# A change to a kernel

A Trainium2 kernel in raw Bass. Each change is traced through the code before it is run; then its result is given, and at the end why.

## The inputs

From the reference program:

~~~python
D_MODEL = 1024
BATCH = 1
SEQ = 512
DEPTH = 2
RET_HEADS = 4
RET_DK = 128
RET_DV = 128
RET_CHUNK = 128
ROPE_BASE = 10000.0
GDN_HEADS = 4
GDN_DK = 128
GDN_DV = 128
GDN_CHUNK = 64
SHORT_CONV = 4
RET_WIDTH = RET_HEADS * RET_DV
GDN_WIDTH = GDN_HEADS * GDN_DV
MIX0_OUT = RET_WIDTH + GDN_WIDTH
MIX0_SPLITS = (RET_HEADS * RET_DK, RET_HEADS * RET_DK, RET_WIDTH, RET_WIDTH,
               GDN_HEADS * GDN_DK, GDN_HEADS * GDN_DK, GDN_WIDTH, GDN_WIDTH,
               GDN_HEADS, GDN_HEADS)
MIX0_IN = sum(MIX0_SPLITS)
D_RNN = D_MODEL
LRU_BLOCKS = 8
LRU_BLOCK = D_RNN // LRU_BLOCKS
LRU_CONV = 4
LRU_C = 8.0
D_FF = ((8 * D_MODEL // 3 + 127) // 128) * 128
FFN_CONV = 3
EPS = 1e-6
N_EVEN = (DEPTH + 1) // 2
N_ODD = DEPTH // 2
HEAD_DIM = 64
SB_HEADS = 8
SWA_HEADS = 8
SWA_KV_HEADS = 2
WINDOW = 128
BLOCK = 128
D_FF_2 = 4 * D_MODEL
ROPE_THETA = 10000.0
NORM_EPS = 1e-6
N_BRANCHES = 2
SB_WIDTH = SB_HEADS * HEAD_DIM
SWA_Q_WIDTH = SWA_HEADS * HEAD_DIM
def setup_inputs(seed=0):
    out = dict(first_inputs(seed))
    for name, value in second_inputs(seed + 1).items():
        if name != "x":
            out[name + "_2"] = value
    return out
def setup_inputs(seed=0):
    import zlib
    import numpy as np
    out = dict(_drawn_inputs(seed))
    spreads = {}
    factors = {'gdn_out_gain': 4.845,
     'lru_b_a': 8.0,
     'lru_b_x': 8.0,
     'ffn_conv_b': 4.536,
     'mix_norm_g_2': 4.674,
     'q_norm_g_2': 8.0,
     'k_norm_g_2': 8.0,
     'sinks_2': 8.0}
    for name, (base, spread) in spreads.items():
        noise = np.random.default_rng([zlib.crc32(name.encode()), seed]).standard_normal(out[name].shape)
        drawn = base * np.exp(spread * noise) if base else spread * noise
        out[name] = __import__('jax').numpy.asarray(drawn.astype(out[name].dtype))
    for name, factor in factors.items():
        out[name] = (out[name] * factor).astype(out[name].dtype)
    return out
~~~

## The kernel

This version passes the check below. Parts that the changes do not touch are left out, as marked.

~~~python
import numpy as np
import concourse.bass as bass
import concourse.mybir as mybir
F32 = mybir.dt.float32
F32R = mybir.dt.float32r
BF16 = mybir.dt.bfloat16
ALU = mybir.AluOpType
ACT = mybir.ActivationFunctionType
AX = mybir.AxisListType
P = 128
T = 512
D = 1024
KT = D // P
TC = T // P
HEADS = 4
DK = 128
# ... lines 17 to 22 left out
LEVELS = 7
# ... lines 24 to 36 left out
    cols, at = {}, 0
# ... lines 38 to 83 left out
ORDER = unit_order()
UNIT = {name: n for n, name in enumerate(ORDER)}
N_UNITS = len(ORDER)
def unit_bank(name):
    kind, *at = name
# ... lines 89 to 95 stand in the diff
EARLY_Y, LATE_Y = (0, 1, 4, 5, 2, 6), (3, 7)
MIX_OUT_BLOCKS = [(m, kk) for m in range(KT) for kk in EARLY_Y] + [(m, kk) for m in range(KT) for kk in LATE_Y]
LATE_BANK = (0, 1, 5, 6, 2, 3, 4, 7)
BANK = {name: unit_bank(name) for name in ORDER}
for _layer in range(LAYERS2):
    for _n, _name in enumerate([_u for _pair in range(4) for _u in between_pairs(_layer, _pair)]):
        BANK[_name] = _n % 2
class Done:
    def __init__(self, sem, plan):
        self.sem, self.plan, self.n = sem, plan, 0
    def mark(self, *event):
        self.n += 1
        self.plan[event] = self.n
        return self.sem, 1
    def at(self, *event):
        return self.sem, self.plan.get(event, 1)
    def now(self):
        return self.sem, self.n
# ... lines 114 to 116 left out
    def mark(self):
        return self.sem, 1
    def at(self, u):
        return self.sem, u + 1
class Arena:
    def __init__(self, nc, name, base):
        self.nc, self.name, self.at = nc, name, base
    def take(self, name, shape, dt=F32):
        size = int(np.prod(shape[1:])) * (2 if dt == BF16 else 4)
        t = self.nc.alloc_sbuf_tensor_at(f"{name}_{self.name}", shape, dt, offset=self.at)
        self.at += -(-size // 32) * 32
        return t
class Kernel:
    def __init__(self, nc, plans, wstream, w_vec, w_con, xT, out):
        self.nc = nc
        self.wstream, self.w_vec, self.w_con, self.xT, self.out = wstream, w_vec, w_con, xT, out
# ... lines 133 to 138 stand in the diff
        self.raw_full = [nc.alloc_semaphore(f"raw_full{s}") for s in range(RAW)]
        self.x_loaded = [nc.alloc_semaphore(f"x_loaded{n}") for n in range(X_PARTS)]
        self.vec_loaded = nc.alloc_semaphore("vec_loaded")
        self.small_loaded = nc.alloc_semaphore("small_loaded")
        self.mix_loaded = nc.alloc_semaphore("mix_loaded")
        self.decay_loaded = nc.alloc_semaphore("decay_loaded")
        self.att_loaded = nc.alloc_semaphore("att_loaded")
        self.out_stored = nc.alloc_semaphore("out_stored")
# ... lines 147 to 156 left out
        self.y_hi = sbuf("y_hi", [P, KT, T], F32R)
# ... lines 158 to 162 left out
        self.sq2 = sbuf("sq", [P, 2, T])
        self.sq = self.sq2[:, 0, :]
        self.eps_col = sbuf("eps_col", [P, 1])
        self.rstd = sbuf("rstd", [P, T])
        self.scale = sbuf("scale", [P, T])
        self.base = arena.at
        self.lru_g = Arena(nc, "k", gates_at).take("lru_g", [P, KT, T])
        self.bank = [nc.alloc_psum_tensor(f"bank{b}", [P, T], F32) for b in range(8)]
        self.ident, self.ones, self.halves = (self.con[:, CON[n][0]:CON[n][0] + P] for n in ("ident", "ones", "halves"))
    def vcol(self, name, i=0, n=1):
        at = VEC[name] + i
        return self.vec[:, at:at + n]
    def const(self, name):
        at, w = CON[name]
        return self.w_con[:, at:at + w]
def mixer_memory(k):
    take = Arena(k.nc, "mix", k.base).take
    k.cos128, k.sin128, k.decay = take("cos", [P, T]), take("sin", [P, T]), take("decay", [P, T])
    k.tri_le, k.levels = take("tri_le", [P, P]), take("levels", [P, LEVELS, P])
    k.col = {n: take(n, [P, HEADS, TC]) for n in ("beta", "g", "gc", "egl", "tail", "kscale")}
    k.t8 = [take(f"t8{i}", [P, TC, HEADS]) for i in range(3)]
    k.neg_a = take("neg_a", [P, HEADS])
# ... lines 185 to 193 stand in the diff
    k.state, k.vnew = take("state", [P, P]), take("vnew", [P, P])
    k.mix_lands = [k.mpad[1][:, 3:], k.mpad[0][:, 3:], k.mpad[2][:, 3:], k.gate_d[:]]
    k.mix_lands += [k.land_r[n][:] for n in (2, 0, 1, 3)]
def ffn_memory(k, arena):
    return ([arena.take(f"fpad{j}", [P, T + 2]) for j in range(2)], [arena.take(f"cv{j}", [P, T]) for j in range(2)])
def lru_memory(k):
    take = Arena(k.nc, "lru", k.base).take
# ... lines 201 to 207 left out
    take = arena.take
# ... lines 209 to 216 left out
    arena.at = shared
# ... lines 218 to 223 left out
    k.rot = Arena(k.nc, "att", k.ssum_at).take("rot", [P, T])
# ... lines 225 to 227 left out
    arena.at = shared
    k.g_t = take("g_t", [P, 2, 2, T])
    k.m_hi, k.m_lo = take("m_hi", [P, KT, T], F32R), take("m_lo", [P, KT, T], F32R)
    arena.at = shared
# ... lines 232 to 237 left out
class Fill:
    def __init__(self, units, piece):
        self.units, self.piece, self.at = list(units), piece, 0
    def part(self, n=1):
        for _ in range(n):
            if self.at < PARTS * len(self.units):
                n_unit, at = divmod(self.at, PARTS)
                self.piece(n_unit, self.units[n_unit], at)
# ... lines 246 to 253 stand in the diff
    for _, j in order:
        next(tasks[j][0], None)
    for steps, *_ in tasks:
        assert next(steps, None) is None
# ... lines 258 to 261 left out
def filling(fill, parts):
    for _ in range(parts - 1):
        fill.part()
# ... lines 265 to 270 left out
    b, at = [(2, 0), (3, 0), (4, 0), (3, T - P)][j]
# ... lines 272 to 276 left out
def ch(x, c):
    return x[:, c * P:c * P + P]
def by_tile(x):
    return x[:].rearrange("p (c i) -> p c i", c=TC)
def pe_program(k):
    pe, bank = k.nc.tensor, k.bank
    act_done, dve_done, unit_done, lo_done = k.act_done, k.dve_done, k.unit_done, k.lo_done
    mark = k.pe_done.mark
# ... lines 285 to 288 left out
        pe.matmul(dst, wh, rh, start=start, stop=False)
        pe.matmul(dst, wh, rl, start=False, stop=False)
        return pe.matmul(dst, wl, rh, start=False, stop=stop)
    def blocks(u, b, ks, xh, xl, K, made=None):
# ... lines 293 to 297 left out
        for kk in ks:
            if made:
                pe.wait_ge(*dve_done.at(*made(kk)))
# ... lines 301 to 317 left out
    def sum_squares(dst, src, stage):
        pe.wait_ge(*dve_done.at("ssum", stage, KT - 1))
        pe.matmul(dst, k.ones, src[:], start=True, stop=True).then_inc(*mark("norm", stage))
# ... lines 321 to 323 left out
    for kk in range(KT):
        pe.wait_ge(*dve_done.at("x", "mix", kk))
# ... lines 326 to 331 left out
    def fill_piece(n, name, at):
        u = UNIT[name]
        blocks(u, BANK[name], range(2 * at, 2 * at + 2), k.x_hi, k.x_lo, KT)
        if at == PARTS - 1:
            emptied[BANK[name]] = (dve_done, ("fill", u))
    first = Fill([("mix", 0, n) for n in range(2, 8)], fill_piece)
    first.part(4)
    pe.wait_ge(*dve_done.at("ba"))
    for c in range(TC):
        mm = pe.transpose(ch(bank[3], c), ch(k.mrot, c), k.ident)
    mm.then_inc(*mark("ba_t"))
    first.part(8)
    pe.wait_ge(k.mix_loaded, 64)
    pe.wait_ge(*dve_done.at("g"))
    g2 = k.col["g"][:].rearrange("p h c -> p (h c)")
# ... lines 347 to 392 stand in the diff
                             3: dve_done.at("pj", hd, 0)}[j])
                if j == 0:
# ... lines 395 to 400 stand in the diff
                mm = pe.matmul(ch(bank[6], c), ch(k.xs, c), ch(k.invT, c), start=True, stop=True)
# ... lines 402 to 415 stand in the diff
        pe.wait_ge(*dve_done.at("invT", hd, LEVELS - 1))
        for c in range(TC):
            pe.matmul(ch(bank[4], c), ch(k.invT, c), ch(k.expg, c), start=True, stop=True)
            mm = pe.matmul(ch(bank[5], c), ch(k.kb, c), ch(k.invT, c), start=True, stop=True)
        mm.then_inc(*mark("uw", hd))
        pe.wait_ge(*dve_done.at("pj", hd, 3))
        for j in range(TC):
            mm = pe.matmul(bank[2][:, j * P:T], k.vt_r[:, j, :], k.pj[:, KEY_AT[j]:KEY_AT[j] + T - j * P],
                           start=j == 0, stop=j == TC - 1)
        mm.then_inc(*mark("ret", hd))
        for c in range(TC):
# ... lines 427 to 440 stand in the diff
    def mix_out_piece(n, name, at):
        u = UNIT[name]
        m, third = divmod(n * PARTS + at, 3)
        b = m % 2
# ... lines 445 to 449 left out
        for i in range(2):
            kk = EARLY_Y[2 * third + i]
            pe.wait_ge(*dve_done.at("mix_y", kk))
# ... lines 453 to 460 left out
    for hd in range(HEADS):
# ... lines 462 to 469 left out
    for four in range(2):
        u = UNIT["mix_out", 6 + four]
        pe.wait_ge(*lo_done.at(u))
        for i, kk in enumerate(LATE_Y):
            pe.wait_ge(*dve_done.at("mix_y", kk))
# ... lines 475 to 510 left out
    for half, between, after in ((0, ("lru_x", 5), [("lru_x", 6), ("lru_x", 7), ("lru_gate", 0)]),
                                 (1, ("lru_gate", 1), [("lru_gate", m) for m in range(2, LRU_TILES)])):
# ... lines 513 to 524 left out
        at = (layer, pair)
# ... lines 526 to 571 left out
        at = (layer, m)
# ... lines 573 to 664 left out
def act_program(k):
    act, bank, vcol = k.nc.scalar, k.bank, k.vcol
    pe_done, act_done, dve_done, unit_done = k.pe_done, k.act_done, k.dve_done, k.unit_done
    hi_done, mark, now = k.hi_done, act_done.mark, act_done.now
# ... lines 669 to 677 left out
    def ln_exp_tables():
        act.preload_act_table_set("natural_log_exp_and_others")
    def inverse_root(dst, src, scale, *event):
        act.activation(dst, src, ACT.Ln, scale=scale, bias=k.eps_col[:]).then_inc(*mark())
        act.wait_ge(*now())
        act.activation(dst, dst, ACT.Exp, scale=-0.5).then_inc(*mark(*event))
# ... lines 684 to 687 left out
    def next_x(stage, m, gain, both_gains=False):
# ... lines 689 to 691 left out
        act.activation(k.sq2[:, m % 2, :], k.h[:, m, :], ACT.Square).then_inc(*mark("h_sq", stage, m))
        if both_gains:
            if m >= 1:
                act.wait_ge(*dve_done.at("ssum2", stage, m - 1))
            act.activation(k.rstd[:], k.h[:, m, :], ACT.Square,
                           scale=vcol("norm_final", m)).then_inc(*mark("h_sq2", stage, m))
# ... lines 698 to 708 left out
    act.dma_start(k.cos128[:], k.const("cos128")).then_inc(k.mix_loaded, 16)
    act.dma_start(k.sin128[:], k.const("sin128")).then_inc(k.mix_loaded, 16)
    act.dma_start(k.tri_le[:], k.const("tri_le")).then_inc(k.mix_loaded, 16)
    act.dma_start(k.levels[:], k.const("levels")).then_inc(k.mix_loaded, 16)
# ... lines 713 to 731 left out
    ln_exp_tables()
# ... lines 733 to 735 left out
    act.activation(k.t8[1][:], k.t8[1][:], ACT.Exp, scale=-1.0).then_inc(*mark())
    act.wait_ge(*now())
    act.activation(k.t8[1][:], k.t8[1][:], ACT.Ln, bias=1.0).then_inc(*mark())
    act.activation(k.neg_a[:], vcol("a_log", 0, HEADS), ACT.Exp).then_inc(*mark("neg_a"))
    first.part(8)
    act.wait_ge(*dve_done.at("tail"))
    act.activation(k.col["egl"][:], bank[7][:, 0:HEADS * TC].rearrange("p (h c) -> p h c", h=HEADS),
# ... lines 743 to 790 stand in the diff
        for c in range(TC):
            fill.part()
# ... lines 793 to 807 stand in the diff
        mixer_head(hd, Fill(more, fill_piece))
    for m in range(KT):
        if m % 4 == 3:
            act.wait_ge(*unit_done.at(UNIT["mix_out", 6 + m // 4]))
            w_split()
        act.wait_ge(*dve_done.at("mix_added", m))
        next_x(("ffn", 0), m, vcol("norm_ffn", m))
    def conv_ffn(layer, next_stage, next_gain, next_at):
        norm(("ffn", layer))
        pad, cv = k.ffn_mem[layer]
        for first, n in FF_GROUPS:
            for i in range(first, first + n):
                for j in range(2):
# ... lines 821 to 826 left out
                    act.activation(cv[j][:], pad[j][:, 2:], ACT.Identity, scale=vcol("ffn_conv", m * 3 + layer * 132 + 2),
                                   bias=vcol("ffn_conv_b", m + layer * 44)).then_inc(*mark("tap", layer, i, j))
                    if j == 0:
                        act.wait_ge(*dve_done.at("conv", layer, i, 0))
                        act.activation(cv[0][:], cv[0][:], ACT.Silu).then_inc(*mark("silu", layer, i))
                act.wait_ge(*dve_done.at("hid", layer, i))
                act.activation(k.y_hi[:, i - first, :], cv[1][:], ACT.Copy).then_inc(*mark("ffn_y", layer, i))
# ... lines 834 to 837 left out
    act.activation(k.c8[:, 0, :], vcol("lru_lambda", 0, LRU_TILES), ACT.Abs).then_inc(*mark())
    act.wait_ge(*now())
    act.activation(k.c8[:, 0, :], k.c8[:, 0, :], ACT.Exp, scale=-1.0).then_inc(*mark())
    act.wait_ge(*now())
    act.activation(k.c8[:, 0, :], k.c8[:, 0, :], ACT.Ln, bias=1.0).then_inc(*mark("lam_log"))
    def lru_x(m):
# ... lines 844 to 847 left out
        act.activation(k.xr[:, m, :], k.lpad[j][:, 3:], ACT.Identity, scale=vcol("lru_conv", m * 4 + 3),
                       bias=vcol("lru_conv_b", m)).then_inc(*mark("lru_tap", m))
        act.wait_ge(*dve_done.at("lru_conv", m))
        act.activation(k.y_hi[:, m, :], k.xr[:, m, :], ACT.Copy).then_inc(*mark("lru_xr", m))
# ... lines 852 to 870 left out
    def lru_decay(first):
        act.wait_ge(*dve_done.at("c8"))
        for m in range(first, first + 2):
# ... lines 874 to 879 left out
            act.activation(k.th[:, j, :], k.rr[:, m % 4, :], ACT.Tanh,
                           scale=k.c8[:, 0, m:m + 1]).then_inc(*mark("lru_tanh", m))
# ... lines 882 to 924 left out
    for dst, name in ((k.negs[:, 0, :], "neg_tri"), (k.negs[:, 1, :], "neg_ones"), (k.masks[:, 0:P], "sb_mask"),
                      (k.masks[:, P:4 * P], "swa_mask"), (k.cos64[:], "cos64"), (k.sin64[:], "sin64")):
# ... lines 927 to 935 left out
        at = (layer, pair)
# ... lines 937 to 964 left out
        at = (layer, m)
# ... lines 966 to 1047 left out
def dve_program(k):
    dve, bank, vcol = k.nc.vector, k.bank, k.vcol
    pe_done, act_done, dve_done, unit_done = k.pe_done, k.act_done, k.dve_done, k.unit_done
    mark, now = dve_done.mark, dve_done.now
    def w_low():
# ... lines 1053 to 1056 left out
        dve.tensor_tensor(k.w_lo[:, u % SPLIT, :], k.raw[:, u % RAW, :], k.w_hi[:, u % SPLIT, :].bitcast(F32),
                          ALU.subtract).then_inc(*k.lo_done.mark())
        k.next_lo += 1
    def next_x(stage, m, gain, both_gains=False):
        dve.wait_ge(*act_done.at("x_hi", stage, m))
        dve.scalar_tensor_tensor(k.x_lo[:, m, :], k.h[:, m, :], gain, k.x_hi[:, m, :].bitcast(F32), ALU.mult,
                                 ALU.subtract).then_inc(*mark("x", stage, m))
        dve.wait_ge(*act_done.at("h_sq", stage, m))
        if m == 0:
            dve.tensor_copy(k.ssum[:], k.sq2[:, 0, :]).then_inc(*mark("ssum", stage, m))
        else:
            dve.wait_ge(*dve_done.at("ssum", stage, m - 1))
            dve.tensor_tensor(k.ssum[:], k.ssum[:], k.sq2[:, m % 2, :], ALU.add).then_inc(*mark("ssum", stage, m))
        if both_gains:
            dve.wait_ge(*act_done.at("h_sq2", stage, m))
            if m == 0:
                dve.tensor_copy(k.ssum2[:], k.rstd[:]).then_inc(*mark("ssum2", stage, m))
            else:
                dve.tensor_tensor(k.ssum2[:], k.ssum2[:], k.rstd[:], ALU.add).then_inc(*mark("ssum2", stage, m))
    def norm(stage):
        dve.wait_ge(*act_done.at("scale", stage))
    def scaled(dst, src, *event):
        return dve.tensor_tensor(dst, src, k.scale[:], ALU.mult).then_inc(*mark(*event))
    def down(units, stage=None, gain=None, gain_at=0, both_gains=False):
        for m, name in enumerate(units):
            u = UNIT[name]
            dve.wait_ge(*unit_done.at(u))
            dve.tensor_tensor(k.h[:, m, :], k.h[:, m, :], bank[BANK[name]][:], ALU.add).then_inc(*mark("added", u))
            w_low()
            if stage:
                next_x(stage, m, k.both_gains[:, m:m + 1] if both_gains else vcol(gain, gain_at + m), both_gains)
    dve.memset(k.eps_col[:], EPS).then_inc(*mark("eps"))
    dve.wait_ge(k.vec_loaded, 16)
    for m in range(KT):
# ... lines 1091 to 1093 left out
        next_x("mix", m, vcol("norm_mix", m))
    norm("mix")
    for j in range(3):
        dve.memset(k.mpad[j][:, 0:3], 0.0).then_inc(*mark())
    def fill_piece(n, name, at):
# ... lines 1099 to 1104 stand in the diff
            dve.wait_ge(*pe_done.at("vr_t", hd - 1))
        if hd > 0 and n in (5, 6):
            dve.wait_ge(*pe_done.at("score", hd - 1, 3))
        dve.wait_ge(*unit_done.at(u))
        scaled(k.mix_lands[n], bank[BANK[name]][:], "fill", u)
        w_low()
    dve.wait_ge(*unit_done.at(UNIT["ba",]))
    scaled(k.mrot[:], bank[BANK["ba",]][:], "ba")
    w_low()
    begun = Fill([("mix", 0, n) for n in range(2)], fill_piece)
    begun.rest()
    first = Fill([("mix", 0, n) for n in range(2, 8)], fill_piece)
    first.part(4)
    dve.wait_ge(*act_done.at("beta"))
    for c in range(TC):
        dve.tensor_tensor(k.t8[0][:, c, :], ch(bank[3], c)[:, HEADS:2 * HEADS], vcol("dt_bias", 0, HEADS),
                          ALU.add).then_inc(*mark("dt"))
    dve.wait_ge(*act_done.at("neg_a"))
    dve.scalar_tensor_tensor(k.t8[2][:], k.t8[0][:], 0.0, k.t8[1][:], ALU.max, ALU.add).then_inc(*mark())
# ... lines 1124 to 1129 left out
    gc_ps = bank[6][:, 0:HEADS * TC].rearrange("p (h c) -> p h c", h=HEADS)
    dve.wait_ge(*pe_done.at("g_sums"))
    dve.tensor_copy(k.col["gc"][:], gc_ps).then_inc(*mark())
    dve.wait_ge(*now())
    dve.tensor_tensor(k.col["tail"][:], gl_ps, k.col["gc"][:], ALU.subtract).then_inc(*mark("tail"))
    dve.wait_ge(*act_done.at("tail"))
    dve.tensor_tensor(k.col["kscale"][:], k.col["kscale"][:], k.col["beta"][:], ALU.mult).then_inc(*mark())
    first.rest()
    dve.wait_ge(k.mix_loaded, 64)
    def scaled_tiles(dst, src, name, hd, *event):
        for c in range(TC):
            dve.tensor_scalar(ch(dst, c), src if src.shape[-1] == P else ch(src, c), k.col[name][:, hd, c:c + 1], None,
# ... lines 1142 to 1189 stand in the diff
                n = T - j * P
                dve.wait_ge(*pe_done.at("score", hd, j))
                dve.wait_ge(k.decay_loaded, 16 * (hd + 1))
                dve.tensor_tensor(k.pj[:, KEY_AT[j]:KEY_AT[j] + n], bank[(2, 3, 5, 2)[j]][:, 0:n], k.decay[:, 0:n],
                                  ALU.mult).then_inc(*mark("pj", hd, j))
            if lev == 1:
                dve.wait_ge(*pe_done.at("qk", hd))
                dve.tensor_tensor(k.dec[:], bank[5][:], k.dec[:], ALU.mult).then_inc(*mark("attn", hd))
# ... lines 1198 to 1241 stand in the diff
        dve.wait_ge(*act_done.at("o_root", hd))
        dve.scalar_tensor_tensor(us[:], bank[7][:], vcol("gdn_gain"), k.rstd[:], ALU.mult, ALU.mult).then_inc(*mark())
        dve.wait_ge(*now())
        dve.tensor_tensor(us[:], us[:], k.mg[:], ALU.mult).then_inc(*mark("o", hd))
        dve.wait_ge(*act_done.at("mix_y", hd + HEADS))
        dve.tensor_tensor(k.y_lo[:, hd + HEADS, :], us[:], k.y_hi[:, hd + HEADS, :].bitcast(F32),
                          ALU.subtract).then_inc(*mark("mix_y", hd + HEADS))
        fill.rest()
    def mix_out_piece(n, name, at):
        m, third = divmod(n * PARTS + at, 3)
        if third == 2:
            dve.wait_ge(*(unit_done.at(UNIT[name]) if at == PARTS - 1 else pe_done.at("mix_begun", m)))
            dve.tensor_tensor(k.h[:, m, :], k.h[:, m, :], bank[m % 2][:], ALU.add).then_inc(*mark("mix_begun", m))
        if at == PARTS - 1:
            w_low()
    for hd in range(HEADS):
# ... lines 1258 to 1261 left out
    for m in range(KT):
# ... lines 1263 to 1265 left out
        dve.tensor_tensor(k.h[:, m, :], k.h[:, m, :], bank[LATE_BANK[m]][:], ALU.add).then_inc(*mark("mix_added", m))
# ... lines 1267 to 1269 left out
    def conv_ffn(layer, next_stage, next_gain, next_at):
# ... lines 1271 to 1274 left out
        for first, n in FF_GROUPS:
            for i in range(first, first + n):
                for j in range(2):
# ... lines 1278 to 1281 left out
                    w0 = m * 3 + layer * 132
                    dve.wait_ge(*act_done.at("tap", layer, i, j))
                    for s in range(2):
                        dve.wait_ge(*now())
                        dve.scalar_tensor_tensor(cv[j][:], pad[j][:, s:s + T], vcol("ffn_conv", w0 + s), cv[j][:],
                                                 ALU.mult, ALU.add).then_inc(*mark("conv", layer, i, j))
                dve.wait_ge(*act_done.at("silu", layer, i))
# ... lines 1289 to 1392 left out
    for kk in range(KT):
# ... lines 1394 to 1396 left out
        at = (layer, pair)
# ... lines 1398 to 1421 left out
    def rope(dst, rot):
        for a in range(0, P, 64):
            lo, hi = slice(a, a + 32), slice(a + 32, a + 64)
            dve.wait_ge(*now())
            dve.tensor_tensor(rot[lo, :], dst[hi, :], k.sin64[hi, :], ALU.mult).then_inc(*mark())
            dve.wait_ge(*now())
            dve.tensor_tensor(rot[hi, :], dst[lo, :], k.sin64[lo, :], ALU.mult).then_inc(*mark())
        dve.wait_ge(*now())
        dve.tensor_tensor(dst[:], dst[:], k.cos64[:], ALU.mult).then_inc(*mark())
        dve.wait_ge(*now())
        return dve.tensor_tensor(dst[:], dst[:], rot[:], ALU.add)
    def window(layer, m):
        at = (layer, m)
# ... lines 1435 to 1468 left out
    def attention(layer):
        def fill_piece(n, name, at):
# ... lines 1471 to 1473 left out
            if name[0] == "merge":
                dst, factor = k.gates[:, name[2], name[3], :], 1.0
            elif name[0] == "kv":
                dst, factor = (k.wk, k.wo)[name[2]], 1.0
            else:
                dst, factor = k.lands[name[3]], 0.125 if name[3] == 0 else 1.0
# ... lines 1480 to 1493 left out
        rope(k.wk, k.rot).then_inc(*mark())
# ... lines 1495 to 1499 left out
    def merge(layer):
        for m in range(KT):
# ... lines 1502 to 1513 left out
            dve.tensor_tensor(g[:, 0, :], g[:, 0, :], g[:, 1, :], ALU.add).then_inc(*mark("merged", layer, m))
            w_low()
            dve.wait_ge(*act_done.at("merged_hi", layer, m))
            dve.tensor_tensor(k.m_lo[:, m, :], g[:, 0, :], k.m_hi[:, m, :].bitcast(F32),
                              ALU.subtract).then_inc(*mark("merged_lo", layer, m))
    for layer in range(LAYERS2):
# ... lines 1520 to 1523 left out
        for g in range(MLP_GROUPS):
            for i in range(KT):
# ... lines 1526 to 1531 left out
                dve.tensor_tensor(k.y_lo[:, i, :], k.rel[:, j, :], k.y_hi[:, i, :].bitcast(F32),
                                  ALU.subtract).then_inc(*mark("mlp_y", layer, g, i))
# ... lines 1534 to 1538 left out
def sp_program(k):
    sp = k.nc.sync
    for u in range(N_UNITS):
        if u == 3:
            sp.wait_ge(k.x_loaded[X_PARTS - 1], 16)
# ... lines 1544 to 1553 stand in the diff
def build(scratch, nc, *args):
    plans = {}
    copies = [scratch.dram_tensor(f"scratch{n}", a.shape, F32, kind="ExternalInput").ap() for n, a in enumerate(args)]
    emit(scratch, plans, *copies)
    emit(nc, plans, *args)
# ... lines 1559 to 1567 left out
    for hd in range(HEADS):
# ... lines 1569 to 1615 left out
def pack_vectors(a):
# ... lines 1617 to 1619 left out
    def taps(x):
        return x.reshape(x.shape[0], -1, P).transpose(2, 1, 0).reshape(P, -1)
# ... lines 1622 to 1639 left out
def constants():
# ... lines 1641 to 1644 left out
    lev = []
# ... lines 1646 to 1662 left out
    for hd in range(HEADS):
# ... lines 1664 to 1685 left out
~~~

## The check

Each version is built for the chip and then run in the instruction-level simulator with its race detector on. The run must end, and the outputs must be finite and agree with the reference within bounds. A version can fail by a data race, a semaphore race, a deadlock, NaN or inf, wrong values, a read of memory that it has not written, or a refusal by the build. The simulator fills memory that was never written with NaN and refuses most reads of bytes that still belong to an earlier tile.

## Change 1, to the kernel above

~~~diff
--- before.py
+++ after.py
@@ -89,7 +89,7 @@
     if kind == "ba":
         return 2
     if kind == "mix" and at[0] == 0:
-        return (0, 1, 4, 5, 0, 1, 4, 0)[at[1]]
+        return (0, 1, 4)[at[1] % 3]
     if kind in ("mix", "merge", "pair", "kv"):
         return at[-1] % 2
     return (2 * at[1] + at[2] if kind == "up" else at[-1]) % 4
@@ -133,6 +133,7 @@
         self.pe_done = Done(nc.alloc_semaphore("pe_done"), plans.setdefault("pe", {}))
         self.act_done = Done(nc.alloc_semaphore("act_done"), plans.setdefault("act", {}))
         self.dve_done = Done(nc.alloc_semaphore("dve_done"), plans.setdefault("dve", {}))
+        self.pool_done = Done(nc.alloc_semaphore("pool_done"), plans.setdefault("pool", {}))
         self.unit_done = Numbered(nc.alloc_semaphore("unit_done"))
         self.hi_done = Numbered(nc.alloc_semaphore("hi_done"))
         self.lo_done = Numbered(nc.alloc_semaphore("lo_done"))
@@ -185,9 +186,12 @@
     k.mpad = [take(f"pad{j}", [P, T + 3]) for j in range(3)]
     k.gate_d = take("gate_d", [P, T])
     k.land_r = [take(f"land_r{j}", [P, T]) for j in range(4)]
-    k.mq, k.mk, k.mv, k.mg, k.mrot = [take(n, [P, T]) for n in ("q", "k", "v", "g", "rot")]
+    k.mq, k.mk, k.mv = [[take(f"{n}{j}", [P, T]) for j in range(2)] for n in ("q", "k", "v")]
     k.vt_r = take("vt_r", [P, TC, P])
     k.pj = take("pj", [P, KEYS])
+    k.mg, k.mrot, k.k_sq = [take(n, [P, T]) for n in ("g", "rot", "k_sq")]
+    k.q_sq = k.sq2[:, 1, :]
+    k.taps = [take("tap", [P, T])[:], k.pj[:, 0:T], k.pj[:, T:2 * T]]
     k.dec, k.decb, k.expg = [take(n, [P, T]) for n in ("dec", "decb", "expg")]
     k.um, k.xs, k.inv, k.invT = [take(n, [P, T]) for n in ("um", "xs", "inv", "invT")]
     k.kb, k.kt = [take(n, [P, T]) for n in ("kb", "kt")]
@@ -246,8 +250,9 @@
                 self.at += 1
     def rest(self):
         self.part(PARTS * len(self.units) - self.at)
+CONV_ORDER = (1, 0, 2)
 def head_shares(hd):
-    return (3, 3, 2, 2, 1) if hd + 1 < HEADS else (2, 2, 1, 1, 1)
+    return (3, 2, 2, 2, 1) if hd + 1 < HEADS else (2, 1, 1, 1, 1)
 def interleave(*tasks):
     order = sorted((first + (last - first) * (i + 1) / n, j)
                    for j, (_, n, first, last) in enumerate(tasks) for i in range(n))
@@ -347,46 +352,57 @@
     pe.matmul(bank[6][:, 0:HEADS * TC], k.tri_le[:], g2, start=True, stop=True)
     pe.matmul(bank[7][:, 0:HEADS * TC], k.ones, g2, start=True, stop=True).then_inc(*mark("g_sums"))
     first.rest()
+    def norm_sums(hd, which):
+        src, b = (k.k_sq[:], 7) if which == "k" else (k.q_sq, 5)
+        pe.wait_ge(*act_done.at(which + "_sq", hd))
+        pe.matmul(bank[b][:], k.ones, src, start=True, stop=True).then_inc(*mark(which + "_sum", hd))
+    pe.wait_ge(*act_done.at("tail"))
+    norm_sums(0, "k")
+    norm_sums(0, "q")
     def mixer_head(hd, fill):
-        share = head_shares(hd)
+        share, following = head_shares(hd), hd + 1 < HEADS
+        mk, mq, mv = k.mk[hd % 2], k.mq[hd % 2], k.mv[hd % 2]
         v_r, q_r, k_r = k.land_r[2], k.land_r[0], k.land_r[1]
+        pe.wait_ge(*act_done.at("q_root", hd))
         for c in range(TC):
             mm = pe.matmul(ch(bank[5], c), k.col["g"][:, hd, c:c + 1].to_broadcast([P, P]), k.tri_le[:], start=True, stop=True)
         mm.then_inc(*mark("g_cols", hd))
-        fill.part(share[0])
         pe.wait_ge(*act_done.at("beta"))
         for c in range(TC):
             mm = pe.matmul(ch(bank[6], c), k.col["beta"][:, hd, c:c + 1].to_broadcast([P, P]), k.ident, start=True, stop=True)
         mm.then_inc(*mark("beta_cols", hd))
-        pe.wait_ge(*act_done.at("k_sq", hd))
-        pe.matmul(bank[3][:], k.ones, k.mrot[:], start=True, stop=True).then_inc(*mark("k_sum", hd))
-        pe.wait_ge(*act_done.at("q_sq", hd))
-        pe.matmul(bank[7][:], k.ones, k.sq, start=True, stop=True).then_inc(*mark("q_sum", hd))
+        fill.part(share[0])
+        pe.wait_ge(*dve_done.at("k_unit", hd))
+        if hd > 0:
+            pe.wait_ge(*act_done.at("ret_root", hd - 1))
+            pe.wait_ge(*dve_done.at("state", hd - 1, TC))
+        for c in range(TC):
+            pe.matmul(ch(bank[4], c), ch(mk, c), ch(mk, c), start=True, stop=True)
+            mm = pe.transpose(ch(bank[3], c), ch(mk, c), k.ident)
+        mm.then_inc(*mark("kk", hd))
         pe.wait_ge(*dve_done.at("fill", UNIT["mix", hd, 4]))
+        if hd > 0:
+            pe.wait_ge(*act_done.at("o_root", hd - 1))
         for c in range(TC):
             mm = pe.transpose(ch(bank[2], c), ch(v_r, c), k.ident)
         mm.then_inc(*mark("vr_t", hd))
         fill.part(share[1])
-        fill.part(share[2])
-        pe.wait_ge(*dve_done.at("k_unit", hd))
+        pe.wait_ge(*dve_done.at("q_unit", hd))
+        pe.wait_ge(*act_done.at("expg", hd))
         for c in range(TC):
-            pe.matmul(ch(bank[4], c), ch(k.mk, c), ch(k.mk, c), start=True, stop=True)
-            mm = pe.transpose(ch(bank[3], c), ch(k.mk, c), k.ident)
-        mm.then_inc(*mark("kk", hd))
-        pe.wait_ge(*dve_done.at("q_unit", hd))
-        for c in range(TC):
-            mm = pe.matmul(ch(bank[5], c), ch(k.mk, c), ch(k.mq, c), start=True, stop=True)
+            mm = pe.matmul(ch(bank[5], c), ch(mk, c), ch(mq, c), start=True, stop=True)
         mm.then_inc(*mark("qk", hd))
         pe.wait_ge(*dve_done.at("um", hd, 0))
         for c in range(TC):
             mm = pe.transpose(ch(bank[6], c), ch(k.um, c), k.ident)
         mm.then_inc(*mark("um_t", hd))
+        fill.part(share[2])
         for lev in range(1, LEVELS):
+            pe.wait_ge(*k.pool_done.at("um", hd, lev))
             pe.wait_ge(*dve_done.at("inv", hd, lev - 1))
             for c in range(TC):
                 mm = pe.matmul(ch(bank[4], c), ch(k.um, c), ch(k.inv, c), start=True, stop=True)
             mm.then_inc(*mark("xs", hd, lev))
-            fill.part(share[3])
             for j in {4: (0,), 5: (1, 2), 6: (3,)}.get(lev, ()):
                 n = T - j * P
                 pe.wait_ge(*{0: dve_done.at("rope", hd), 1: dve_done.at("vb", hd), 2: dve_done.at("attn", hd),
@@ -395,6 +411,9 @@
                     pe.wait_ge(*act_done.at("vr_t", hd))
                 pe.matmul(bank[(2, 3, 5, 2)[j]][:, 0:n], k_r[:, j * P:j * P + P], q_r[:, j * P:T],
                           start=True, stop=True).then_inc(*mark("score", hd, j))
+            if following and lev == LEVELS - 1:
+                norm_sums(hd + 1, "k")
+            fill.part(share[3])
             pe.wait_ge(*act_done.at("xs", hd, lev))
             pe.wait_ge(*dve_done.at("invT", hd, lev - 1))
             for c in range(TC):
@@ -402,14 +421,14 @@
             mm.then_inc(*mark("invT", hd, lev))
             if lev < LEVELS - 1:
                 if lev == 1:
-                    pe.wait_ge(*act_done.at("q_root", hd))
+                    pe.wait_ge(*(dve_done.at("o", hd - 1) if hd > 0 else act_done.at("k_root", hd)))
                 for c in range(TC):
                     mm = pe.matmul(ch(bank[7], c), ch(k.invT, c), ch(k.xs, c), start=True, stop=True)
                 mm.then_inc(*mark("inv", hd, lev))
             if lev == 2:
                 pe.wait_ge(*dve_done.at("kt", hd))
                 for c in range(TC):
-                    mm = pe.transpose(ch(bank[3], c), ch(k.mv, c), k.ident)
+                    mm = pe.transpose(ch(bank[3], c), ch(mv, c), k.ident)
                 mm.then_inc(*mark("v_t", hd))
             if lev < LEVELS - 1:
                 fill.part(share[4])
@@ -427,14 +446,19 @@
             fill.part()
             pe.wait_ge(*act_done.at("wt", hd))
             pe.wait_ge(*dve_done.at("state", hd, c))
-            pe.matmul(bank[6][:, 0:P], ch(k.mk, c), k.state[:], start=True, stop=True).then_inc(*mark("ws", hd, c))
+            pe.matmul(bank[6][:, 0:P], ch(mk, c), k.state[:], start=True, stop=True).then_inc(*mark("ws", hd, c))
+            if c == 0 and following:
+                pe.wait_ge(*act_done.at("k_root", hd + 1))
+            pe.matmul(ch(bank[7], c), k.state[:], ch(mq, c), start=True, stop=False)
             if c == 0:
+                if following:
+                    norm_sums(hd + 1, "q")
                 pe.wait_ge(*act_done.at("ret_sq", hd))
                 pe.matmul(bank[3][:], k.ones, k.sq, start=True, stop=True).then_inc(*mark("ret_sum", hd))
             pe.wait_ge(*dve_done.at("vnew", hd, c))
             pe.matmul(bank[4][:, 0:P], ch(k.kt, c), k.vnew[:], start=True, stop=True).then_inc(*mark("kv", hd, c))
-            pe.matmul(ch(bank[7], c), k.state[:], ch(k.mq, c), start=True, stop=False)
             pe.matmul(ch(bank[7], c), k.vnew[:], ch(k.dec, c), start=False, stop=True).then_inc(*mark("o", hd, c))
+        fill.part()
         pe.wait_ge(*act_done.at("o_sq", hd))
         pe.matmul(bank[2][:], k.ones, k.sq, start=True, stop=True).then_inc(*mark("o_sum", hd))
         fill.rest()
@@ -743,48 +767,71 @@
                    ACT.Exp).then_inc(*mark())
     act.activation(k.col["kscale"][:], k.col["gc"][:], ACT.Exp).then_inc(*mark())
     act.activation(k.col["tail"][:], k.col["tail"][:], ACT.Exp).then_inc(*mark("tail"))
+    def taps(hd, j):
+        dst, w0 = (k.mq, k.mk, k.mv)[j][hd % 2], hd * 4 + j * 16
+        act.wait_ge(*dve_done.at("fill", UNIT["mix", hd, CONV_ORDER.index(j)]))
+        if hd >= 2:
+            act.wait_ge(*dve_done.at("o", hd - 2))
+        if (hd, j) != (0, CONV_ORDER[0]):
+            act.wait_ge(*k.pool_done.at("conv", *((hd, 1) if j == 0 else (hd, 0) if j == 2 else (hd - 1, 2))))
+        act.activation(dst[:], k.mpad[j][:, 3:], ACT.Copy, scale=vcol("gdn_conv", w0 + 3)).then_inc(*mark())
+        for s in range(3):
+            act.activation(k.taps[s], k.mpad[j][:, s:s + T], ACT.Copy,
+                           scale=vcol("gdn_conv", w0 + s)).then_inc(*mark("taps", hd, j))
+    def silu(hd, which):
+        j, x = {"q": (0, k.mq), "k": (1, k.mk), "v": (2, k.mv)}[which]
+        x = x[hd % 2][:]
+        act.wait_ge(*k.pool_done.at("conv", hd, j))
+        act.activation(x, x, ACT.Silu).then_inc(*mark("silu", hd, which))
+        if which != "v":
+            act.wait_ge(*now())
+            act.activation(k.k_sq[:] if which == "k" else k.q_sq, x, ACT.Square).then_inc(*mark(which + "_sq", hd))
+    def norm_root(hd, which):
+        dst, b = (k.k_sq[:], 7) if which == "k" else (k.q_sq, 5)
+        act.wait_ge(*pe_done.at(which + "_sum", hd))
+        inverse_root(dst, bank[b][:], 1.0, which + "_root", hd)
+    for j in CONV_ORDER:
+        taps(0, j)
+    for which in "kqv":
+        silu(0, which)
+    ln_exp_tables()
     first.rest()
+    for which in "kq":
+        norm_root(0, which)
     def mixer_head(hd, fill):
-        share = head_shares(hd)
+        share, following = head_shares(hd), hd + 1 < HEADS
         if hd > 0:
             act.wait_ge(*dve_done.at("pj", hd - 1, 3))
         at = CON["ret_decay"][0] + hd * T
         act.dma_start(k.decay[:], k.w_con[:, at:at + T]).then_inc(k.decay_loaded, 16)
-        ln_exp_tables()
         act.wait_ge(*dve_done.at("dec_log", hd))
         act.activation(k.dec[:], k.dec[:], ACT.Exp).then_inc(*mark("dec", hd))
         act.activation(k.expg[:], bank[5][:], ACT.Exp).then_inc(*mark("expg", hd))
         fill.part(share[0])
-        act.wait_ge(*dve_done.at("conv", hd, 1))
-        act.activation(k.mk[:], k.mk[:], ACT.Silu).then_inc(*mark())
-        act.wait_ge(*now())
-        act.activation(k.mrot[:], k.mk[:], ACT.Square).then_inc(*mark("k_sq", hd))
-        act.wait_ge(*dve_done.at("conv", hd, 0))
-        act.activation(k.mq[:], k.mq[:], ACT.Silu).then_inc(*mark())
-        act.wait_ge(*now())
-        act.activation(k.sq, k.mq[:], ACT.Square).then_inc(*mark("q_sq", hd))
-        act.wait_ge(*dve_done.at("conv", hd, 2))
-        act.activation(k.mv[:], k.mv[:], ACT.Silu).then_inc(*mark("v", hd))
+        act.wait_ge(*dve_done.at("fill", UNIT["mix", hd, 7]))
         act.activation(k.mg[:], k.gate_d[:], ACT.Silu).then_inc(*mark("gate", hd))
         act.activation(k.land_r[3][:], k.land_r[3][:], ACT.Silu).then_inc(*mark("gate_r", hd))
-        fill.part(share[1])
-        ln_exp_tables()
-        act.wait_ge(*pe_done.at("k_sum", hd))
-        inverse_root(k.rstd[:], bank[3][:], 1.0, "k_root", hd)
-        act.wait_ge(*pe_done.at("q_sum", hd))
-        inverse_root(k.sq, bank[7][:], 1.0, "q_root", hd)
         act.wait_ge(*pe_done.at("vr_t", hd))
         act.activation(k.vt_r[:], by_tile(bank[2]), ACT.Copy).then_inc(*mark("vr_t", hd))
+        fill.part(share[1])
         fill.part(share[2])
         for lev in range(1, LEVELS):
             act.wait_ge(*pe_done.at("xs", hd, lev))
             act.activation(k.xs[:], bank[4][:], ACT.Copy).then_inc(*mark("xs", hd, lev))
             fill.part(share[3])
+            if following and lev < 4:
+                taps(hd + 1, CONV_ORDER[lev - 1])
+            if following and lev in (3, 4, 5):
+                silu(hd + 1, "kqv"[lev - 3])
+            if lev == 5:
+                ln_exp_tables()
+            if following and lev == LEVELS - 1:
+                norm_root(hd + 1, "k")
             if lev < LEVELS - 1:
                 fill.part(share[4])
         act.wait_ge(*pe_done.at("uw", hd))
-        act.activation(k.mv[:], bank[4][:], ACT.Copy).then_inc(*mark("us", hd))
-        act.activation(k.mk[:], bank[5][:], ACT.Copy).then_inc(*mark("wt", hd))
+        act.activation(k.mv[hd % 2][:], bank[4][:], ACT.Copy).then_inc(*mark("us", hd))
+        act.activation(k.mk[hd % 2][:], bank[5][:], ACT.Copy).then_inc(*mark("wt", hd))
         act.wait_ge(*pe_done.at("ret", hd))
         act.activation(k.mrot[:], bank[2][:], ACT.Copy).then_inc(*mark("ret", hd))
         act.activation(k.sq, bank[2][:], ACT.Square).then_inc(*mark("ret_sq", hd))
@@ -793,15 +840,18 @@
             if c == 0:
                 act.wait_ge(*pe_done.at("ret_sum", hd))
                 inverse_root(k.rstd[:], bank[3][:], 1.0 / DK, "ret_root", hd)
+                if following:
+                    norm_root(hd + 1, "q")
             if c == TC - 1:
                 act.wait_ge(*dve_done.at("ret", hd))
                 act.activation(k.y_hi[:, hd, :], k.mrot[:], ACT.Copy).then_inc(*mark("mix_y", hd))
+        fill.part()
         act.wait_ge(*pe_done.at("o", hd, TC - 1))
         act.activation(k.sq, bank[7][:], ACT.Square).then_inc(*mark("o_sq", hd))
         act.wait_ge(*pe_done.at("o_sum", hd))
         inverse_root(k.rstd[:], bank[2][:], 1.0 / DK, "o_root", hd)
         act.wait_ge(*dve_done.at("o", hd))
-        act.activation(k.y_hi[:, hd + HEADS, :], k.mv[:], ACT.Copy).then_inc(*mark("mix_y", hd + HEADS))
+        act.activation(k.y_hi[:, hd + HEADS, :], k.mv[hd % 2][:], ACT.Copy).then_inc(*mark("mix_y", hd + HEADS))
         fill.rest()
     for hd in range(HEADS):
         more = [("mix", hd + 1, n) for n in range(8)] if hd + 1 < HEADS else [("mix_out", n) for n in range(6)]
@@ -1099,6 +1149,8 @@
         if at < PARTS - 1:
             return
         u, hd, n = UNIT[name], name[1], name[2]
+        if hd > 0 and n < 3:
+            dve.wait_ge(*act_done.at("taps", hd - 1, CONV_ORDER[n]))
         if hd > 0 and n == 3:
             dve.wait_ge(*act_done.at("gate", hd - 1))
         if hd > 0 and n == 4:
@@ -1142,48 +1194,52 @@
                               ALU.mult).then_inc(*mark(*event))
     def every_tile(x):
         return x.to_broadcast([P, TC, P])
+    def norm_unit(hd, which):
+        dve.wait_ge(*act_done.at(which + "_root", hd))
+        if which == "k":
+            x = k.mk[hd % 2][:]
+            dve.tensor_tensor(x, x, k.k_sq[:], ALU.mult).then_inc(*mark("k_unit", hd))
+        else:
+            x = k.mq[hd % 2][:]
+            dve.scalar_tensor_tensor(x, x, DK ** -0.5, k.q_sq, ALU.mult, ALU.mult).then_inc(*mark("q_unit", hd))
+    norm_unit(0, "k")
+    norm_unit(0, "q")
+    def rope(x, rot, hd):
+        dve.wait_ge(*now())
+        dve.tensor_tensor(rot[0:64, :], x[64:128, :], k.sin128[64:128, :], ALU.mult).then_inc(*mark())
+        dve.wait_ge(*now())
+        dve.tensor_tensor(rot[64:128, :], x[0:64, :], k.sin128[0:64, :], ALU.mult).then_inc(*mark())
+        dve.wait_ge(*now())
+        dve.tensor_tensor(x[:], x[:], k.cos128[:], ALU.mult).then_inc(*mark())
+        dve.wait_ge(*now())
+        dve.tensor_tensor(x[:], x[:], rot[:], ALU.add).then_inc(*mark("rope", hd))
     def mixer_head(hd, fill):
-        share = head_shares(hd)
+        share, following = head_shares(hd), hd + 1 < HEADS
+        mk, mq, us = k.mk[hd % 2], k.mq[hd % 2], k.mv[hd % 2]
         q_r, k_r, g_r = k.land_r[0], k.land_r[1], k.land_r[3]
-        for j, dst in ((1, k.mk), (0, k.mq), (2, k.mv)):
-            w0 = hd * 4 + j * 16
-            dve.tensor_scalar(dst[:], k.mpad[j][:, 3:], vcol("gdn_conv", w0 + 3), None, ALU.mult).then_inc(*mark())
-            for s in range(3):
-                dve.wait_ge(*now())
-                dve.scalar_tensor_tensor(dst[:], k.mpad[j][:, s:s + T], vcol("gdn_conv", w0 + s), dst[:], ALU.mult,
-                                         ALU.add).then_inc(*mark("conv", hd, j))
-            if j == 1:
-                dve.wait_ge(*pe_done.at("g_cols", hd))
-                for c in range(TC):
-                    dve.tensor_scalar(ch(k.dec, c), ch(bank[5], c), k.col["gc"][:, hd, c:c + 1], 0.0, ALU.subtract,
-                                      ALU.min).then_inc(*mark("dec_log", hd))
-                fill.part(share[0])
-        fill.part(share[1])
-        dve.wait_ge(*act_done.at("expg", hd))
+        big_u, um, inv, invT, rot = k.decb, k.um, k.inv, k.invT, k.mrot
+        dve.wait_ge(*pe_done.at("g_cols", hd))
+        for c in range(TC):
+            dve.tensor_scalar(ch(k.dec, c), ch(bank[5], c), k.col["gc"][:, hd, c:c + 1], 0.0, ALU.subtract,
+                              ALU.min).then_inc(*mark("dec_log", hd))
+        fill.part(share[0])
+        dve.wait_ge(*act_done.at("dec", hd))
         dve.wait_ge(*pe_done.at("beta_cols", hd))
-        dve.tensor_tensor(k.decb[:], k.dec[:], bank[6][:], ALU.mult).then_inc(*mark())
+        dve.tensor_tensor(big_u[:], k.dec[:], bank[6][:], ALU.mult).then_inc(*mark())
         dve.wait_ge(*now())
         dve.tensor_tensor(by_tile(k.dec), by_tile(k.dec), every_tile(k.tri_le[:, None, :]), ALU.mult).then_inc(*mark())
-        dve.wait_ge(*act_done.at("k_root", hd))
-        dve.tensor_tensor(k.mk[:], k.mk[:], k.rstd[:], ALU.mult).then_inc(*mark("k_unit", hd))
-        dve.wait_ge(*act_done.at("q_root", hd))
-        dve.scalar_tensor_tensor(k.mq[:], k.mq[:], DK ** -0.5, k.sq, ALU.mult, ALU.mult).then_inc(*mark("q_unit", hd))
-        fill.part(share[2])
-        big_u, um, inv, invT = k.decb, k.um, k.inv, k.invT
-        def level(n):
-            return every_tile(k.levels[:, n:n + 1, :])
         dve.wait_ge(*pe_done.at("kk", hd))
-        dve.tensor_tensor(big_u[:], bank[4][:], k.decb[:], ALU.mult).then_inc(*mark())
+        dve.tensor_tensor(big_u[:], bank[4][:], big_u[:], ALU.mult).then_inc(*mark())
         dve.wait_ge(*now())
-        dve.tensor_tensor(by_tile(um), by_tile(big_u), level(0), ALU.mult).then_inc(*mark("um", hd, 0))
+        dve.tensor_tensor(by_tile(um), by_tile(big_u), every_tile(k.levels[:, 0:1, :]), ALU.mult).then_inc(*mark("um", hd, 0))
         dve.wait_ge(*now())
         dve.tensor_tensor(by_tile(invT), every_tile(k.ident[:, None, :]), by_tile(um),
                           ALU.subtract).then_inc(*mark("invT", hd, 0))
+        fill.part(share[1])
         dve.wait_ge(*pe_done.at("um_t", hd))
-        dve.wait_ge(*dve_done.at("invT", hd, 0))
-        dve.tensor_tensor(by_tile(um), by_tile(big_u), level(1), ALU.mult).then_inc(*mark())
         dve.tensor_tensor(by_tile(inv), every_tile(k.ident[:, None, :]), by_tile(bank[6]),
                           ALU.subtract).then_inc(*mark("inv", hd, 0))
+        fill.part(share[2])
         for lev in range(1, LEVELS):
             fill.part(share[3])
             for j in {4: (0,), 5: (1, 2), 6: (3,)}.get(lev, ()):
@@ -1198,44 +1254,39 @@
                 scaled_tiles(k.kb, bank[3][:], "kscale", hd)
                 scaled_tiles(k.kt, bank[3][:], "tail", hd, "kt", hd)
             if lev < LEVELS - 1:
-                dve.wait_ge(*act_done.at("xs", hd, lev))
-                dve.tensor_tensor(by_tile(um), by_tile(big_u), level(lev + 1), ALU.mult).then_inc(*mark())
                 dve.wait_ge(*pe_done.at("inv", hd, lev))
                 dve.tensor_tensor(inv[:], inv[:], bank[7][:], ALU.subtract).then_inc(*mark("inv", hd, lev))
-            dve.wait_ge(*pe_done.at("invT" if lev == LEVELS - 1 else "inv", hd, lev))
+            dve.wait_ge(*pe_done.at("invT", hd, lev))
             dve.tensor_tensor(invT[:], invT[:], bank[6][:], ALU.subtract).then_inc(*mark("invT", hd, lev))
             if lev in (2, 3):
-                rot, x = k.mrot, (q_r, k_r)[lev - 2]
-                dve.wait_ge(*now())
-                dve.tensor_tensor(rot[0:64, :], x[64:128, :], k.sin128[64:128, :], ALU.mult).then_inc(*mark())
-                dve.wait_ge(*now())
-                dve.tensor_tensor(rot[64:128, :], x[0:64, :], k.sin128[0:64, :], ALU.mult).then_inc(*mark())
-                dve.wait_ge(*now())
-                dve.tensor_tensor(x[:], x[:], k.cos128[:], ALU.mult).then_inc(*mark())
-                dve.wait_ge(*now())
-                dve.tensor_tensor(x[:], x[:], rot[:], ALU.add).then_inc(*mark("rope", hd))
+                rope((q_r, k_r)[lev - 2], rot, hd)
             if lev == 4:
                 dve.wait_ge(*pe_done.at("v_t", hd))
-                dve.tensor_tensor(k.mq[:], k.mq[:], k.expg[:], ALU.mult).then_inc(*mark())
+                dve.tensor_tensor(mq[:], mq[:], k.expg[:], ALU.mult).then_inc(*mark())
                 dve.wait_ge(*now())
                 scaled_tiles(k.expg, bank[3][:], "beta", hd, "vb", hd)
             if lev < LEVELS - 1:
                 fill.part(share[4])
         dve.memset(k.state[:], 0.0).then_inc(*mark("state", hd, 0))
-        us, rot = k.mv, k.mrot
         for c in range(TC):
-            fill.part()
+            dve.wait_ge(*act_done.at("us", hd))
             dve.wait_ge(*pe_done.at("ws", hd, c))
             dve.tensor_tensor(k.vnew[:], ch(us, c), bank[6][:, 0:P], ALU.subtract).then_inc(*mark("vnew", hd, c))
-            dve.wait_ge(*pe_done.at("o", hd, c))
+            dve.wait_ge(*pe_done.at("kv", hd, c))
             dve.scalar_tensor_tensor(k.state[:], k.state[:], k.col["egl"][:, hd, c:c + 1], bank[4][:, 0:P], ALU.mult,
                                      ALU.add).then_inc(*mark("state", hd, c + 1))
+            if c == 0 and following:
+                norm_unit(hd + 1, "k")
             if c == 1:
                 dve.wait_ge(*act_done.at("ret_root", hd))
                 dve.tensor_tensor(rot[:], rot[:], k.rstd[:], ALU.mult).then_inc(*mark("ret_scaled", hd))
             if c == 2:
                 dve.wait_ge(*dve_done.at("ret_scaled", hd))
                 dve.tensor_tensor(rot[:], rot[:], g_r[:], ALU.mult).then_inc(*mark("ret", hd))
+            if c == 3 and following:
+                norm_unit(hd + 1, "q")
+            fill.part()
+        fill.part()
         dve.wait_ge(*act_done.at("mix_y", hd))
         dve.tensor_tensor(k.y_lo[:, hd, :], rot[:], k.y_hi[:, hd, :].bitcast(F32),
                           ALU.subtract).then_inc(*mark("mix_y", hd))
@@ -1544,10 +1595,33 @@
         if u >= RAW:
             sp.wait_ge(*k.lo_done.at(u - RAW))
         sp.dma_start(k.raw[:, u % RAW, :], k.wstream[u]).then_inc(k.raw_full[u % RAW], 16)
+def pool_program(k):
+    pool, pe_done, dve_done, mark, now = k.nc.gpsimd, k.pe_done, k.dve_done, k.pool_done.mark, k.pool_done.now
+    def conv(hd, j):
+        dst = (k.mq, k.mk, k.mv)[j][hd % 2]
+        pool.wait_ge(*k.act_done.at("taps", hd, j))
+        for s in range(3):
+            pool.wait_ge(*now())
+            pool.tensor_tensor(dst[:], dst[:], k.taps[s], ALU.add).then_inc(*mark("conv", hd, j))
+    def mask(hd, lev):
+        pool.wait_ge(*(pe_done.at("xs", hd, lev - 1) if lev > 1 else pe_done.at("um_t", hd)))
+        if lev == 1:
+            pool.wait_ge(*dve_done.at("invT", hd, 0))
+        pool.tensor_tensor(by_tile(k.um), by_tile(k.decb), k.levels[:, lev:lev + 1, :].to_broadcast([P, TC, P]),
+                           ALU.mult).then_inc(*mark("um", hd, lev))
+    for j in CONV_ORDER:
+        conv(0, j)
+    for hd in range(HEADS):
+        mask(hd, 1)
+        for lev in range(2, LEVELS):
+            mask(hd, lev)
+            if hd + 1 < HEADS and lev < 5:
+                conv(hd + 1, CONV_ORDER[lev - 2])
 def emit(nc, plans, *args):
     k = Kernel(nc, plans, *args)
     memory(k)
     sp_program(k)
+    pool_program(k)
     pe_program(k)
     act_program(k)
     dve_program(k)
~~~

### Trace

1. Hunks in order.
 - `unit_bank`: layer-0 mix units rotate over banks 0, 1, 4.
 - New semaphore `pool_done`.
 - `mq`, `mk`, `mv` become pairs; new `k_sq`, `tap`; `q_sq` is `sq2[:, 1]`; `k.taps` is `[tap, pj[:, 0:T], pj[:, T:2 * T]]`.
 - `CONV_ORDER`; new `head_shares`.
 - PE: `norm_sums` on banks 7 and 5; kk, qk, score and state products moved; waits on `pool_done`.
 - ACT: `taps`, `silu`, `norm_root` run one head ahead.
 - DVE: the convolution and the masks of levels 1 to 6 leave; `norm_unit` added; the `vnew`/`state` waits change.
 - Pool: `conv` on `mq`/`mk`/`mv` and `taps`; `mask` from `decb` into `um`.

2. Bank rotation. Units 0..7 give 0, 1, 4, 0, 1, 4, 0, 1. Does bank 4 collide with kk or xs of a head? `mixer_head` fills carry `("mix", hd + 1, n)`, and for kind "mix" the test `at[0] == 0` selects layer 0 only. Later layers return `at[-1] % 2`. Bank 4 is used only by the first fill, before kk(0), which waits `k_unit` on DVE, issued after `first.rest()` there. Closed.

3. Operands. Pool works on `dst`, `k.taps[s]`, `um`, `decb` and `levels`, all taken from the SBUF arena, so the ban on GpSimd touching PSUM, as the Trainium skill's PSUM page states, is respected. All are full-partition. Growth is three extra [P, T] for q, k, v plus `k_sq` and `tap`, 10 KiB per partition; the arena total is left out, so no sum is formed.

4. Start-up. ACT `taps(0, 1)` waits fill unit 0, as `CONV_ORDER.index(1)` is 0 and `mix_lands[0]` is `mpad[1]`: the mapping agrees. `taps(0, 2)` waits unit 2, finished by the first 12 parts. The second call waits pool conv of the preceding one, which waits only `taps`. No cycle: neither waits for anything ACT issues later. `k_sq` and `q_sq` are written by `silu` before `norm_sums(0, ...)`, which waits `k_sq`/`q_sq`. Banks 7 and 5 are read by `norm_root` before PE reuses them: bank 5 by the `q_root` wait before g_cols, bank 7 by the `k_root` wait at level 1.

5. Mask chain. `mask(hd, 1)` waits `um_t` and `invT` 0, so both readers of level-0 `um` are finished. `mask(hd, lev)` waits xs lev-1, the last reader. PE's xs waits `pool_done` um. `decb` is next written by DVE in head hd+1, after invT 6, which PE issues after xs 6, which follows mask 6. Closed.

6. Convolution accumulators. Pool's three adds each carry `pool.wait_ge(*now())`, and the first waits `act_done.at("taps", hd, j)`, the third tap, hence the Copy into `dst` too. Writing `mk[(hd+1) % 2]` during head hd needs head hd-1 finished: `if hd >= 2: ... dve_done.at("o", hd - 2)`. The later DVE read of `us` for `mix_y` is also past, since ACT has waited `dec_log` of the following head.

7. Shared bytes in `pj`. Taps 1 and 2 of head hd+1 sit in `pj[:, 0:1024]` during head hd. Head hd-1's `ret` read of `pj` is past, since ACT waited `pe_done.at("ret", hd - 1)`. Question: are the taps dead before DVE writes head hd's own `pj`?
 Pool, hd = 0: mask 1; mask 2, conv(1, k); mask 3, conv(1, q); mask 4, conv(1, v); mask 5; mask 6. So conv v comes after mask 4.
 DVE writes `pj` for j = 0 at level 4, `{4: (0,), 5: (1, 2), 6: (3,)}`, 512 columns.

8. Possible orders for that write. DVE waits `pe_done.at("score", hd, 0)` and `decay_loaded`. PE issues score 0 at level 4 after `pe.wait_ge(*k.pool_done.at("um", hd, 4))`, `dve_done.at("inv", hd, 3)`, `dve_done.at("rope", hd)` and `act_done.at("vr_t", hd)`. The um 4 increment precedes conv(hd+1, v) on Pool, so it says nothing about that conv. Rope and inv 3 are DVE events that do not wait on Pool. PE's wait for ACT's xs 4 comes after score 0.

9. Could the fill supply the missing order? Shares (3, 2, 2, 2, 1): seven parts before the levels, 10, 13, 16 after levels 1, 2, 3. At the end of level 3 DVE finishes part 15 and calls `w_low`. Its opening lines are left out; if it waits for a split ACT issues at its own part 15, that split follows `taps(hd + 1, 2)` on ACT, and orders ACT's tap writes. It does not order Pool's reads: ACT first waits `pool_done` for conv v in `silu(hd + 1, "v")`, at level 5. DVE's level-4 parts 16 and 17 return early at `if at < PARTS - 1`. The next event that implies conv v is mask 5, which PE needs only for xs 5. Nothing printed orders conv v's reads of `taps[1]` and `taps[2]` before the `pj` write of j = 0.

10. Do the bytes overlap? `KEY_AT` and `KEYS` are left out. The printed slices have lengths 512, 384, 256, 128, in all 1280. In a buffer of 1280 columns any 512-wide piece starts at 768 or lower, so it meets 0:1024 wherever it is placed. Only a `pj` with slack could avoid it; the name KEYS and the packed slices suggest none.

11. Is the window real? Conv v is three dependent two-input Pool adds of 512 columns, and the Trainium skill's GPSIMD page puts such adds near 2.6 cycles an element, about 1.1 us each. Meanwhile PE, once the other waits of step 8 are met, needs only xs 4 and score 0 after mask 4, then DVE writes. Taps 1 and 2 are read in the second and third adds. Values may go wrong as well, but the unordered pair exists on every head with a successor, 0 to 2.

12. Remaining places. State: DVE waits `kv` instead of `o` before overwriting `state`; PE now issues `ch(bank[7], c)` from `state` before kv, and matmuls complete in program order, so the read is finished. `vnew` rewriting waits ws(c+1), later on PE than o(c): closed. Bank 7 for o in a head with a successor waits `k_root(hd+1)`: closed. `norm_sums(hd + 1, "q")` on bank 5 follows ACT's `wt` read of it, waited before. `k_sum` on bank 7 at level 6 follows inv 5's read by DVE, implied by the wait on `inv` 5: closed. `rstd` for ret and o remains behind DVE's waits on ACT.

13. Weighing. The first hazard met is in head 0, level 4: Pool's conv(1, v) reads `pj[:, 0:1024]` as taps while DVE writes `pj` for score 0, with no semaphore between them. Wrong values would follow only on some schedules. The doubt is the unseen layout of `pj` and unseen waits in the fill helpers. Forecast: a data race reported in SBUF.

Verdict before the run: it fails with a data race (chance of passing: 30 in 100).

### Result

The version failed with a data race.

~~~text
RaceCondition: Single-core race (core 0)
WRITE(pj_mix_99) without proper synchronization with prior op READ(pj_mix_99) which is Pool instruction #26, but this WRITE is only synchronized with Pool instructions through #24.
Prior Instruction I-1067 :  PL TensorTensor wait:S[pool_done]>=20 out=[dt.float32@v1_mix_97_set:[[512, 128], [1, 512]]] in=[dt.float32@v1_mix_97_set:[[512, 128], [1, 512]], dt.float32@pj_mix_99_set:[[1280, 128], [1, 512]]] op=AluOpType.add  update:S[pool_done]++1
Current Instruction I-18597 : DVE TensorTensor wait:S[decay_loaded]>=16 out=[dt.float32@pj_mix_99_set:[[1280, 128], [1, 512]]] in=[dt.float32@bank2_set:[[512, 128], [1, 512]], dt.float32@decay_mix_71_set:[[512, 128], [1, 512]]] op=AluOpType.mult  update:S[dve_done]++1
~~~

## Trying a fix

Step 9 found this fault. pool_done>=20 marks the second add of conv(1, 2), Pool #26, reading pj[:, 0:512]; #24 is mask(0, 4), all that score 0 orders. The 1280 columns settle step 10. DVE must wait for the conv before its j = 0 write.

~~~diff
--- before.py
+++ after.py
@@ -1247,4 +1247,6 @@
                 dve.wait_ge(*pe_done.at("score", hd, j))
                 dve.wait_ge(k.decay_loaded, 16 * (hd + 1))
+                if following and j == 0:
+                    dve.wait_ge(*k.pool_done.at("conv", hd + 1, 2))
                 dve.tensor_tensor(k.pj[:, KEY_AT[j]:KEY_AT[j] + n], bank[(2, 3, 5, 2)[j]][:, 0:n], k.decay[:, 0:n],
                                   ALU.mult).then_inc(*mark("pj", hd, j))
~~~

The event's planned count is its third add, so both pj tap reads and ACT's writes precede every score write. No cycle shows: conv v needs mask 4, hence xs 3, and ACT's taps at level 3, whose unit ends with part 12; DVE has then done 18 parts. The last head needs no wait. The remaining risk is a second fault, later in the run or in left-out lines. Chance of passing: 82 in 100.

The patched version passed the check.

The pass confirms that, for the simulator, the added wait orders the `pj` tap reads before DVE's score writes, and that no second fault stood behind it; the patched version was not run on a chip. It cures the fault. It gives up the overlap of DVE's level 4 work, from the j = 0 score write on, with Pool's third convolution. `KEY_AT` is unprinted, so whether j = 0 alone needs the third add stays open. No other place needs mending.

## Why change 1 failed

The deciding rule, from the code and the race report: a write must be ordered after every earlier read of its bytes, and on one queue an earlier increment says nothing of a later read. Before the change DVE did the convolutions itself and `pj` held no taps, so its score writes had no Pool read to follow. The Trainium skill's overview calls unsynchronised concurrent access by independent engines a real hazard, so a chip could sum scores as taps (not run).

The trace in hindsight. Steps 7 to 10 decided it, and they hold.

Step 2 is false in "selects layer 0 only" and "Later layers return": names are `("mix", hd + 1, n)`, so `at[0]` is the head, and the test selects head 0. Step 1 has the same slip, "layer-0 mix units". The conclusion there stands.

Step 10 lacked `KEYS` and `KEY_AT`; with the buffer's size known its overlap is certain. Step 8's "do not wait on Pool" is true of direct waits only: `inv` 3 follows PE's level 3 products, which stand behind mask 3; that mask precedes conv v, so the step's conclusion stands. Step 9 rested on unseen opening lines of `w_low`; the race report confirms that nothing there ordered the read. No second fault was named, and the patched version showed none.

To carry over. When scratch for one engine is laid over another engine's buffer, find for each write the semaphore increment on the last scratch read of the bytes it writes, or on a later compute instruction or drain of the same engine, and a chain of waits that puts the write after it. An increment that precedes that read on the same queue does not order it.
